# A change to a kernel

A Trainium2 kernel in Tile for eight cores. Each change is traced through the code before it is run; then its result is given, and at the end why.

## The inputs

From the reference program:

~~~python
D_MODEL = 1024
BATCH = 1
SEQ = 512
DEPTH = 2
GRID_W = 64
CTX_LEN = 256
N_MIXERS = 2
N_ATTN_LAYERS = (DEPTH + 1) // 2
N_SSM_LAYERS = DEPTH // 2
EPS = 1e-6
HEAD_DIM = 64
N_HEADS = D_MODEL // HEAD_DIM
N_KV_HEADS = N_HEADS // 4
Q_PER_KV = N_HEADS // N_KV_HEADS
Q_DIM = N_HEADS * HEAD_DIM
QKV_DIM = (N_HEADS + 2 * N_KV_HEADS) * HEAD_DIM
WINDOW = 128
BLOCK = 128
ROPE_FREQS = HEAD_DIM // 4
ROPE_BASE = 10000.0
D_INNER = 2 * D_MODEL
SSM_HEAD_DIM = 64
SSM_HEADS = D_INNER // SSM_HEAD_DIM
SSM_GROUPS = 8
HEADS_PER_GROUP = SSM_HEADS // SSM_GROUPS
D_STATE = 128
D_CONV = 3
CHUNK = 128
CONV_DIM = D_INNER + 2 * SSM_GROUPS * D_STATE
IN_PROJ_DIM = D_INNER + CONV_DIM + 2 * SSM_HEADS
D_FF = ((8 * D_MODEL // 3 + 255) // 256) * 256
kernel_name = "hybrid_swa_ssd_diffusion_trunk"
F32 = jnp.float32
~~~

## The kernel

This version passes the check below. Parts that the changes do not touch are left out, as marked.

~~~python
import numpy as np
import ml_dtypes
from concourse import mybir
import concourse.bass as bass
BF = mybir.dt.bfloat16
F32 = mybir.dt.float32
I32 = mybir.dt.int32
AF = mybir.ActivationFunctionType
OP = mybir.AluOpType
AX = mybir.AxisListType
G8 = [list(range(8))]
ALL = ("core_a", "core_b", "hbm")
EPS = 1e-6
def input_shard_spec():
    return {
        "ada_w": (None, None, ALL),
        "ada_b": (None, ALL),
        "attn_w_o": (None, None, ALL),
        "ssm_w_out": (None, ALL, None),
        "ffn_w_gate": (None, None, ALL),
        "ffn_w_up": (None, None, ALL),
        "ffn_w_down": (None, ALL, None),
    }
def _consts():
# ... lines 25 to 34 left out
    P = np.zeros((128, 128))
# ... lines 36 to 46 left out
    row, col = t // 64, t % 64
# ... lines 48 to 60 left out
    sel = np.zeros((128, 4, 64))
# ... lines 62 to 70 left out
    return np.concatenate(list(parts.values()), axis=1).astype(ml_dtypes.bfloat16), off
def kernel(tc, ins, outs):
    nc = tc.nc
    V, A, PE, PL, SP = nc.vector, nc.scalar, nc.tensor, nc.gpsimd, nc.sync
    arr, off = _consts()
    cdram = nc.inline_tensor(arr, name="kconsts")
    NC_ = arr.shape[1]
    pid = nc.partition_id()
    ds = bass.ds
    with tc.sbuf_pool(name="sb", bufs=1) as sb, tc.sbuf_pool(name="wk", bufs=2) as wk, \
            tc.psum_pool(name="ps", bufs=4) as ps, tc.psum_pool(name="ps2", bufs=2) as ps2:
        def pb(shape, dt=F32):
            return ps.tile(shape, dt, name="b", tag="b")
        def pb2(shape, dt=F32):
            return ps2.tile(shape, dt, name="s2", tag="s2")
        def mm(out, l, r, start=True, stop=True, sk=False):
            PE.matmul(out, lhsT=l, rhs=r, start=start, stop=stop, skip_group_check=sk)
        def rsqrt_newton(y, x, tmp, iters=2):
            V.tensor_scalar(y.bitcast(I32), x.bitcast(I32), 1, None, OP.logical_shift_right)
            V.tensor_scalar(y.bitcast(I32), y.bitcast(I32), -1, 0x5F3759DF, OP.mult, OP.add)
            for _ in range(iters):
                V.scalar_tensor_tensor(tmp, y, -0.5, y, OP.mult, OP.mult)
                V.tensor_tensor(tmp, tmp, x, OP.mult)
                V.scalar_tensor_tensor(y, tmp, 1.5, y, OP.add, OP.mult)
        evac_i = [0]
        def evac(out, in_):
            evac_i[0] += 1
            if evac_i[0] % 2:
                A.copy(out, in_)
            else:
                V.tensor_copy(out, in_)
        xt = wk.tile([96, 1024], BF, name="xt", tag="junk", bufs=3)
        SP.dma_start(out=xt[0:64, :], in_=ins["x"][0, ds(pid * 64, 64), :])
        SP.dma_start(out=xt[64:96, :], in_=ins["ctx"][0, ds(pid * 32, 32), :])
        c16 = sb.tile([16, 128], BF, name="c16")
        SP.dma_start(out=c16[0:8, :], in_=ins["c"][0, :].rearrange("(k p) -> k p", p=128))
        SP.dma_start(out=c16[8:16, :], in_=ins["c_ctx"][:].rearrange("(k p) -> k p", p=128))
        cst = sb.tile([128, NC_], BF, name="cst")
        A.dma_start(out=cst[:], in_=cdram[:, :])
        def C(k, n=None):
            o, w = off[k]
            return cst[:, o:o + (n or w)]
        ident = C("ident")
        ada = [wk.tile([128, 8, 768], BF, name=f"ada{l}", tag="hh", bufs=3) for l in range(2)]
        SP.dma_start(out=ada[0][:], in_=ins["ada_w"][0].rearrange("(k p) n -> p k n", p=128))
        rows = sb.tile([62, 128], BF, name="rows")
        A.dma_start(out=rows[0:6, :], in_=ins["ada_b"][0, :].rearrange("(k p) -> k p", p=128))
        A.dma_start(out=rows[6:12, :], in_=ins["ada_b"][1, :].rearrange("(k p) -> k p", p=128))
        for i, (nm, l) in enumerate([("norm_mix_g", 0), ("norm_ffn_g", 0), ("norm_mix_g", 1), ("norm_ffn_g", 1)]):
            A.dma_start(out=rows[12 + 8 * i:20 + 8 * i, :], in_=ins[nm][l, :].rearrange("(k p) -> k p", p=128))
        cw, cb = ins["ssm_conv_w"], ins["ssm_conv_b"]
        for tap in range(3):
            r0 = 44 + 4 * tap
            A.dma_start(out=rows[r0:r0 + 2, :], in_=cw[0, tap, ds(pid * 256, 256)].rearrange("(k p) -> k p", p=128))
            A.dma_start(out=rows[r0 + 2:r0 + 3, :], in_=cw[0, tap, ds(pid * 128 + 2048, 128)].unsqueeze(0))
            A.dma_start(out=rows[r0 + 3:r0 + 4, :], in_=cw[0, tap, ds(pid * 128 + 3072, 128)].unsqueeze(0))
        A.dma_start(out=rows[56:58, :], in_=cb[0, ds(pid * 256, 256)].rearrange("(k p) -> k p", p=128))
        A.dma_start(out=rows[58:59, :], in_=cb[0, ds(pid * 128 + 2048, 128)].unsqueeze(0))
        A.dma_start(out=rows[59:60, :], in_=cb[0, ds(pid * 128 + 3072, 128)].unsqueeze(0))
        A.dma_start(out=rows[60:62, :], in_=ins["ssm_norm_g"][0, ds(pid * 256, 256)].rearrange("(k p) -> k p", p=128))
        cbrow = sb.tile([1, 384], BF, name="cbrow")
        A.dma_start(out=cbrow[:, 0:256], in_=cb[0:1, ds(pid * 256, 256)])
        A.dma_start(out=cbrow[:, 256:384], in_=cb[0:1, ds(pid * 128 + 2048, 128)])
        small = sb.tile([128, 32], BF, name="small")
        A.dma_start(out=small[:, 0:2], in_=ins["attn_sinks"][0, ds(pid * 2, 2)].partition_broadcast(128))
        for d in range(2):
            A.dma_start(out=small[:, 4 + 4 * d:8 + 4 * d], in_=ins["ssm_dt_bias"][0, d, ds(pid * 4, 4)].partition_broadcast(128))
            A.dma_start(out=small[:, 12 + 4 * d:16 + 4 * d], in_=ins["ssm_A_log"][0, d, ds(pid * 4, 4)].partition_broadcast(128))
        A.dma_start(out=small[:, 20:24], in_=ins["ssm_D"][0, ds(pid * 4, 4)].partition_broadcast(128))
        gfb = sb.tile([64, 1024], BF, name="gfb")
        A.dma_start(out=gfb[:], in_=ins["final_norm_g"][:].partition_broadcast(64))
        wqkv = ins["attn_w_qkv"][0]
        kp = lambda ap: ap.rearrange("(k p) n -> p k n", p=128)
        kvh = pid // 2
        xo = sb.tile([128, 6, 128], BF, name="xo")
        SP.dma_start(out=xo[:, 0:2, :], in_=ins["ctx"][0, :, ds(pid * 128, 128)].rearrange("(t p) d -> p t d", p=128))
        SP.dma_start(out=xo[:, 2:6, :], in_=ins["x"][0, :, ds(pid * 128, 128)].rearrange("(t p) d -> p t d", p=128))
        wq = sb.tile([128, 8, 128], BF, name="wq")
        wkd = sb.tile([128, 8, 2, 64], BF, name="wkd")
        wv = sb.tile([128, 8, 64], BF, name="wv")
        SP.dma_start(out=wq[:], in_=kp(wqkv[:, ds(pid * 128, 128)]))
        for u in range(2):
            SP.dma_start(out=wkd[:, :, u, :], in_=kp(wqkv[:, ds(kvh * 64 + 1024, 64)]))
        SP.dma_start(out=wv[:], in_=kp(wqkv[:, ds(kvh * 64 + 1280, 64)]))
        wo = sb.tile([128, 8, 128], BF, name="wo")
        SP.dma_start(out=wo[:], in_=kp(ins["attn_w_o"][0]))
        wg, wu, wd = [], [], []
        def alloc_ffn(l):
            wg.append(wk.tile([128, 8, 352], BF, name=f"wg{l}", tag="wg", bufs=1))
            wu.append(wk.tile([128, 8, 352], BF, name=f"wu{l}", tag="wu", bufs=1))
            wd.append(wk.tile([128, 3, 1024], BF, name=f"wd{l}", tag="wd", bufs=1))
        def load_ffn(l):
            alloc_ffn(l)
            SP.dma_start(out=wg[l][:], in_=kp(ins["ffn_w_gate"][l]))
            SP.dma_start(out=wu[l][:], in_=kp(ins["ffn_w_up"][l]))
            SP.dma_start(out=wd[l][:, 0:2, :], in_=ins["ffn_w_down"][l, 0:256, :].rearrange("(k p) n -> p k n", p=128))
            SP.dma_start(out=wd[l][0:96, 2, :], in_=ins["ffn_w_down"][l, 256:352, :])
        load_ffn(0)
        SP.dma_start(out=ada[1][:], in_=ins["ada_w"][1].rearrange("(k p) n -> p k n", p=128))
        win = ins["ssm_w_in"][0]
        wx = sb.tile([128, 8, 4, 128], BF, name="wx")
        wz = sb.tile([128, 8, 264], BF, name="wz")
        wdt = sb.tile([128, 8, 64], BF, name="wdt")
        SP.dma_start(out=wx[:, :, 0:2, :].rearrange("p k a b -> p k (a b)"), in_=kp(win[:, ds(pid * 256 + 2048, 256)]))
        SP.dma_start(out=wx[:, :, 2, :], in_=kp(win[:, ds(pid * 128 + 4096, 128)]))
        SP.dma_start(out=wx[:, :, 3, :], in_=kp(win[:, ds(pid * 128 + 5120, 128)]))
        SP.dma_start(out=wz[:, :, 0:256], in_=kp(win[:, ds(pid * 256, 256)]))
        SP.dma_start(out=wdt[:], in_=kp(win[:, 6144:6208]))
        wout = sb.tile([128, 2, 1024], BF, name="wout")
        SP.dma_start(out=wout[:], in_=ins["ssm_w_out"][0].rearrange("(k p) n -> p k n", p=128))
        load_ffn(1)
        junk = wk.tile([128, 1024], BF, name="junk", tag="junk", bufs=3)
        st = sb.tile([128, 8], F32, name="st")
        A.activation(junk[0:96, :], xt[:], AF.Square, accum_out=st[0:96, 0:1])
        V.tensor_scalar(st[0:96, 1:2], st[0:96, 0:1], 1.0 / 1024, EPS, OP.mult, OP.add)
        rsqrt_newton(st[0:96, 2:3], st[0:96, 1:2], st[0:96, 3:4], 3)
        xh = wk.tile([96, 1024], BF, name="xh", tag="junk", bufs=3)
        V.tensor_scalar(xh[:], xt[:], st[0:96, 2:3], None, OP.mult)
        xg_m = sb.tile([128, 8, 96], BF, name="xg_m")
        pT = pb([128, 8, 96], BF)
# ... lines 191 to 193 left out
        xg = wk.tile([128, 8, 768], BF, name="xg", tag="hh", bufs=3)
        def gather(out, msg, stream, pat="R p f -> S p R f"):
            with tc.collective(replica_groups=G8, shared_outs=[out], sems=1, stream=stream) as cc:
                (r,) = cc.sems
                inc = cc.remote_dma_broadcast_einops(out, msg, remote_sem=r, repeat=pat)
                cc.wait_inc(r, inc, acquire=[out])
        def alltoall(out, msg, stream, pat="R p S f -> S p R f"):
            with tc.collective(replica_groups=G8, shared_outs=[out], sems=1, stream=stream) as cc:
                (r,) = cc.sems
                inc = cc.remote_dma_broadcast_einops(out, msg, remote_sem=r, rearrange=pat)
                cc.wait_inc(r, inc, acquire=[out])
        gather(xg[:], xg_m[:].rearrange("p k t -> p (k t)"), "a")
        pT = pb([128, 78], BF)
        PE.transpose(pT[:, 62:78], c16[:], ident[0:16, 0:16])
        PE.transpose(pT[:, 0:62], rows[:], ident[0:62, 0:62])
        scT = sb.tile([128, 16], BF, name="scT")
        A.activation(scT[:], pT[:, 62:78], AF.Silu)
        cols = sb.tile([128, 62], F32, name="cols")
        V.tensor_copy(cols[:], pT[:, 0:62])
        mods, own = [], []
        for l in range(2):
            pm = pb([128, 6, 2])
# ... lines 216 to 219 left out
            mo = sb.tile([128, 12], F32, name=f"mo{l}")
            V.tensor_tensor(mo[:].rearrange("p (j s) -> p j s", s=2), pm[:],
                            cols[:, 6 * l:6 * l + 6].unsqueeze(2).to_broadcast([128, 6, 2]), OP.add)
            mf = sb.tile([128, 8, 12], F32, name=f"mf{l}")
            gather(mf[:], mo[:], "m")
            mods.append(mf[:].rearrange("p r (j s) -> p (r j) s", s=2))
            ow = sb.tile([128, 6, 2], F32, name=f"own{l}")
            V.tensor_copy(ow[:], mf[:].rearrange("p r (j s) -> p (r j s)", s=2).rearrange("p (m d s) -> p m d s", m=6, s=2)[:, :, ds(pid, 1), :].rearrange("p m o s -> p (m o) s"))
            own.append(ow)
        gown = sb.tile([128, 4], F32, name="gown")
        V.tensor_copy(gown[:], cols[:, 12:44].rearrange("p (m d) -> p m d", d=8)[:, :, ds(pid, 1)].rearrange("p m o -> p (m o)"))
        Aown = sb.tile([128, 3, 2], F32, name="Aown")
        for i, (l, m, g) in enumerate([(0, 4, 1), (1, 1, 2), (1, 4, 3)]):
            V.tensor_scalar(Aown[:, i, :], own[l][:, m, :], 1.0, gown[:, g:g + 1], OP.add, OP.mult)
        A0 = sb.tile([128, 8, 2], F32, name="A0")
        V.scalar_tensor_tensor(A0[:], mods[0][:, 8:16, :], 1.0, cols[:, 12:20].unsqueeze(2).to_broadcast([128, 8, 2]), OP.add, OP.mult)
        res = sb.tile([128, 768], F32, name="res0")
        for t0, t1 in ((0, 4), (4, 6)):
            pT = pb([128, t1 - t0, 128], BF)
            for t in range(t0, t1):
                PE.transpose(pT[:, t - t0, :], xo[:, t, :], ident)
            V.tensor_copy(res[:, 128 * t0:128 * t1], pT[:].rearrange("p a b -> p (a b)"))
        hT0 = wk.tile([128, 8, 768], BF, name="hT0", tag="hh", bufs=3)
        xgv = xg[:].rearrange("p r (k t) -> p r k t", k=8)
        for k in range(8):
            V.tensor_scalar(hT0[:, k, 0:256].rearrange("p (r t) -> p r t", r=8), xgv[:, :, k, 64:96],
                            A0[:, k, 1:2], mods[0][:, k, 1:2], OP.mult, OP.add)
        for k in range(8):
            V.tensor_scalar(hT0[:, k, 256:768].rearrange("p (r t) -> p r t", r=8), xgv[:, :, k, 0:64],
                            A0[:, k, 0:1], mods[0][:, k, 0:1], OP.mult, OP.add)
        qT = sb.tile([128, 768], BF, name="qT")
        kT = sb.tile([128, 768], BF, name="kT")
        vt = sb.tile([128, 6, 64], BF, name="vt")
        def vproj(t):
            p = pb([128, 64])
            for k in range(8):
                mm(p[:], hT0[:, k, 128 * t:128 * t + 128], wv[:, k, :], k == 0, k == 7)
            evac(vt[:, t, :], p[:])
        for wt, dst in ((wkd, kT), (wq, qT)):
            p = pb([128, 256])
            for k in range(8):
                l = wt[:, k, :, :].rearrange("p a b -> p (a b)") if wt is wkd else wt[:, k, :]
                mm(p[:], l, hT0[:, k, 0:256], k == 0, k == 7)
            evac(dst[:, 0:256], p[:])
        for t in range(2):
            vproj(t)
        for wt, dst in ((wkd, kT), (wq, qT)):
            p = pb([128, 512])
            for k in range(8):
                l = wt[:, k, :, :].rearrange("p a b -> p (a b)") if wt is wkd else wt[:, k, :]
                mm(p[:], l, hT0[:, k, 256:768], k == 0, k == 7)
            raw = wk.tile([128, 512], BF, name="raw", tag="k1", bufs=4)
            A.copy(raw[:], p[:])
            p2 = pb([128, 512])
            mm(p2[:], C("rot"), raw[:])
            t1 = wk.tile([128, 512], BF, name="ropet", tag="k1", bufs=4)
# ... lines 276 to 280 left out
        nsink = sb.tile([128, 2], F32, name="nsink")
        V.tensor_scalar(nsink[:], small[:, 0:2], -1.0, None, OP.mult)
        sinkf = sb.tile([128, 2], F32, name="sinkf")
        V.tensor_copy(sinkf[:], small[:, 0:2])
        streams = [(0, 256), (256, 256), (512, 256)]
        oTs = [sb.tile([128, n], BF, name=f"oT{i}") for i, (_, n) in enumerate(streams)]
        rcv_o = []
        def attn_block(tq, oT, col):
            kts = [0, 1]
            masks = {}
            if tq >= 2:
                n = tq - 2
                for b in (n - 1, n, n + 1):
                    if 0 <= b < 4:
                        kts.append(2 + b)
                        if b == n - 1:
                            masks[2 + b] = "nlo"
                        elif b == n + 1:
                            masks[2 + b] = "nhi"
            W = 128 * len(kts)
            mx = wk.tile([128, 8], F32, name="mx", tag="mx")
            pr = wk.tile([128, 2, 640], BF, name="pr", tag="pr", bufs=3)
            sps = []
            for h in range(2):
                S = pb2([128, 1024])
                hp = slice(64 * h, 64 * h + 64)
                qs = qT[hp, 128 * tq:128 * tq + 128]
                mm(S[:, 0:256], qs, kT[hp, 0:256])
                for j, kt in enumerate(kts[2:]):
                    o = S[:, 256 + 128 * j:384 + 128 * j]
                    m = masks.get(kt)
                    mm(o, qs, kT[hp, 128 * kt:128 * kt + 128], True, m is None)
                    if m:
                        mm(o, ident, C(m), False, True)
                V.reduce_max(mx[:, h:h + 1], S[:, 0:W], axis=AX.X)
                sps.append(S)
            nm = mx[:, 2:4]
            V.scalar_tensor_tensor(nm, mx[:, 0:2], -0.125, nsink[:], OP.mult, OP.min)
            V.tensor_tensor(mx[:, 6:8], nm, sinkf[:], OP.add)
            es = wk.tile([128, 2], F32, name="es", tag="es")
            A.activation(es[:], mx[:, 6:8], AF.Exp)
            for h in range(2):
                A.activation(pr[:, h, 0:W], sps[h][:, 0:W], AF.Exp, bias=nm[:, h:h + 1], scale=0.125, accum_out=mx[:, 4 + h:5 + h])
            rc = wk.tile([128, 2], F32, name="rc", tag="rc")
            V.tensor_tensor(rc[:], mx[:, 4:6], es[:], OP.add)
            V.reciprocal(rc[:], rc[:])
            po = pb([128, 2, 64])
            for h in range(2):
                pT = pb([128, 640], BF)
                for j in range(len(kts)):
                    PE.transpose(pT[:, 128 * j:128 * j + 128], pr[:, h, 128 * j:128 * j + 128], ident)
                prT = wk.tile([128, 640], BF, name="prT", tag="k1", bufs=4)
                evac(prT[:, 0:W], pT[:, 0:W])
                for j, kt in enumerate(kts):
                    mm(po[:, h, :], prT[:, 128 * j:128 * j + 128], vt[:, kt, :], j == 0, j == len(kts) - 1)
            ob = wk.tile([128, 2, 64], BF, name="ob", tag="ob")
            V.tensor_tensor(ob[:], po[:], rc[:].unsqueeze(2).to_broadcast([128, 2, 64]), OP.mult)
            pT = pb([128, 128], BF)
            PE.transpose(pT[:], ob[:].rearrange("p a b -> p (a b)"), ident)
            evac(oT[:, col:col + 128], pT[:])
        for si, (s0, n) in enumerate(streams):
            for t in range(n // 128):
                attn_block(s0 // 128 + t, oTs[si], 128 * t)
            r = wk.tile([128, 8, 256], BF, name="rcvo", tag="rcv", bufs=6)
            gather(r[:], oTs[si][:], si)
            rcv_o.append(r)
        def norm_send(x, n, ai, s, stream):
            nt = n // 128
            msgf = wk.tile([128, 130], F32, name="nmsg", tag="nmsg", bufs=3)
            msg = msgf[:].bitcast(BF)
            V.tensor_scalar(msg[:, 0:n], x, Aown[:, ai, s:s + 1], None, OP.mult)
            sq = wk.tile([128, 256], BF, name="sq", tag="sq")
            A.activation(sq[:, 0:n], x, AF.Square)
            p = pb([128, 2])
            for j in range(nt):
                mm(p[:, j:j + 1], sq[:, 128 * j:128 * j + 128], C("ones", 1))
            V.tensor_copy(msgf[:, n // 2:n // 2 + nt], p[:, 0:nt])
            r = wk.tile([128, 8, 130], F32, name="rcvn", tag="rcv", bufs=6)
            gather(r[:, :, 0:n // 2 + nt], msgf[:, 0:n // 2 + nt], stream)
            return r
        def norm_recv(r, n, sh, hT, c0):
            nt = n // 128
            sm = wk.tile([128, 8], F32, name="nsm", tag="nsm", bufs=3)
# ... lines 364 to 368 left out
            dg = wk.tile([128, 256], BF, name="dg", tag="dg")
# ... lines 370 to 373 left out
            rb = wk.tile([128, 256], BF, name="rb", tag="rb")
# ... lines 375 to 378 left out
        KT = [128, 128, 96]
        def ffn_up(l, hT, c0, n):
            act = wk.tile([128, 3, 256], BF, name="act", tag="act", bufs=3)
            for ct in range(3):
                w = KT[ct]
                p = pb([128, 2, 256])
                for gi, wt in enumerate((wg[l], wu[l])):
                    for k in range(8):
                        mm(p[0:w, gi, 0:n], wt[:, k, 128 * ct:128 * ct + w], hT[:, k, c0:c0 + n], k == 0, k == 7)
                sg = wk.tile([128, 256], BF, name="sg", tag="sg", bufs=3)
                A.activation(sg[0:w, 0:n], p[0:w, 0, 0:n], AF.Silu)
                V.tensor_tensor(act[0:w, ct, 0:n], p[0:w, 1, 0:n], sg[0:w, 0:n], OP.mult)
            return act
        def rowpar(lhs, rhs, kn, n, stream):
            msg = wk.tile([128, 8, 256], BF, name="amsg", tag="amsg", bufs=2)
            for s2 in range(4):
                p = pb([128, 2, 256])
                for u in range(2):
                    S = 2 * s2 + u
                    for k in range(kn):
                        mm(p[:, u, 0:n], lhs(k, S), rhs(k), k == 0, k == kn - 1)
                evac(msg[:, 2 * s2:2 * s2 + 2, 0:n], p[:, :, 0:n])
            r = wk.tile([128, 8, 256], BF, name="rcva", tag="rcv", bufs=6)
            alltoall(r[:, :, 0:n], msg[:, :, 0:n], stream)
            return r
        def reduce8(r, n):
            p = pb([128, n])
            for R in range(8):
                mm(p[:], ident, r[:, R, 0:n], R == 0, R == 7)
            return p
        def axpy(dst, p, g, x):
            V.scalar_tensor_tensor(dst, p, g, x, OP.mult, OP.add)
        x1 = x2 = res
        hT1 = wk.tile([128, 8, 768], BF, name="hT1", tag="hh", bufs=3)
        hT2 = wk.tile([128, 8, 768], BF, name="hT2", tag="hh", bufs=3)
        rn1, rn2 = [], []
        SRC = [1, 0, 0]
        for si, (s0, n) in enumerate(streams):
# ... lines 417 to 422 left out
        for si, (s0, n) in enumerate(streams):
# ... lines 424 to 426 left out
        for si, (s0, n) in enumerate(streams):
            p = reduce8(ra[si], n)
            axpy(x2[:, s0:s0 + n], p[:], own[0][:, 5, SRC[si]:SRC[si] + 1], x1[:, s0:s0 + n])
            rn2.append(norm_send(x2[:, s0:s0 + n], n, 1, SRC[si], si))
        dtb = sb.tile([128, 8], F32, name="dtb")
        V.tensor_copy(dtb[:], small[:, 4:12])
        Aneg = sb.tile([128, 8], F32, name="Aneg")
        A.activation(Aneg[:], small[:, 12:20], AF.Exp)
        V.tensor_scalar(Aneg[:], Aneg[:], -1.0, None, OP.mult)
        Df = sb.tile([128, 4], F32, name="Df")
        V.tensor_copy(Df[:], small[:, 20:24])
        Did = sb.tile([128, 4, 128], BF, name="Did")
        for h in range(4):
            V.tensor_scalar(Did[:, h, :], ident, Df[:, h:h + 1], None, OP.mult)
        dgw = sb.tile([128, 3, 4, 128], BF, name="dgw")
        for tap in range(3):
            for t in range(4):
                V.tensor_scalar(dgw[:, tap, t, :], ident, cols[:, 44 + 4 * tap + t:45 + 4 * tap + t], None, OP.mult)
        V.tensor_copy(wz[:, :, 256:264].rearrange("p k (d h) -> p k d h", d=2),
                      wdt[:].rearrange("p k (d h) -> p k d h", d=2)[:, :, :, ds(pid * 4, 4)])
        uT = sb.tile([128, 4, 514], BF, name="uT")
        uC = sb.tile([128, 3, 258], BF, name="uC")
# ... lines 449 to 452 left out
        DT = sb.tile([128, 6, 8], F32, name="DT")
        ab = sb.tile([128, 2, 6, 4], BF, name="ab")
        szs = [sb.tile([128, 256], BF, name=f"sz{c}") for c in range(4)]
        xtm = sb.tile([128, 6, 384], BF, name="xtm")
        xd = sb.tile([128, 4, 2, 4, 64], BF, name="xd")
        def dt_calc(t0, nt, raws):
            x = wk.tile([128, 2, 8], F32, name="dtx", tag="dtx")
            for i, p in enumerate(raws):
                V.tensor_tensor(x[:, i, :], p, dtb[:], OP.add)
            e = wk.tile([128, 2, 8], F32, name="dte", tag="dte")
            V.scalar_tensor_tensor(e[:], x[:], -1.0, x[:], OP.mult, OP.max)
            A.activation(e[:], e[:], AF.Exp, scale=-1.0)
            A.activation(e[:], e[:], AF.Ln, bias=1.0)
            d = DT[:, t0:t0 + nt, :]
            V.scalar_tensor_tensor(d, x[:], 0.0, e[:], OP.max, OP.add)
            V.tensor_tensor(ab[:, :, t0:t0 + nt, :].rearrange("p d t h -> p t d h"), d.rearrange("p t (d h) -> p t d h", d=2),
                            Aneg[:].rearrange("p (d h) -> p d h", d=2).unsqueeze(1).to_broadcast([128, nt, 2, 4]), OP.mult)
        def decays(t0, nt, chained):
# ... lines 471 to 486 left out
            E = wk.tile([128, 6, 2, 4], F32, name="E", tag="E", bufs=3)
            A.activation(E[:], p[:], AF.Exp)
            w = wk.tile([128, 2, 2, 4], F32, name="wgt", tag="wgt", bufs=3)
            V.tensor_tensor(w[:], DT[:, t0:t0 + nt, :].rearrange("p t (d h) -> p t d h", d=2),
                            E[:, 2:4, :, :].rearrange("p d t h -> p t d h"), OP.mult)
            return E, w
        def conv_tm(u, o, t):
            p = pb([128, 384])
            mm(p[:], C("ones")[0:1, 0:128], cbrow[:], True, False, True)
            for ti in range(3):
                for tap in range(3):
                    mm(p[:, 128 * ti:128 * ti + 128], u[:, ti, o + tap:o + tap + 128], dgw[:, tap, ti, :], False, ti == 2 and tap == 2, True)
            A.activation(xtm[:, t, :], p[:], AF.Silu)
        def scale_x(out, t, w):
            V.tensor_tensor(out, xtm[:, t, 0:256].rearrange("p (h q) -> p h q", h=4).unsqueeze(1).to_broadcast([128, 2, 4, 64]),
                            w.unsqueeze(3).to_broadcast([128, 2, 4, 64]), OP.mult)
# ... lines 503 to 519 left out
        for t in range(2):
            xs = wk.tile([128, 2, 4, 64], BF, name="xs", tag="xs", bufs=3)
            scale_x(xs[:], t, w[:, t])
            mm(ph[:], xtm[:, t, 256:384], xs[:].rearrange("p d h q -> p (d h q)"), t == 0, t == 1)
        hbf = sb.tile([128, 2, 4, 4, 64], BF, name="hbf")
# ... lines 525 to 545 left out
        BC = sb.tile([128, 2, 512], BF, name="BC")
        for i in range(2):
            p = pb([128, 512])
            for tap in range(3):
                mm(p[:], dgw[:, tap, 2 + i, :], uT[:, 2 + i, tap:tap + 512], tap == 0, tap == 2)
            A.activation(BC[:, i, :], p[:], AF.Silu, bias=cols[:, 58 + i:59 + i])
        for c in range(4):
# ... lines 553 to 557 left out
        Sst = sb.tile([128, 4, 512], BF, name="Sst")
        for c in range(4):
            xs = wk.tile([128, 2, 4, 64], BF, name="xs", tag="xs", bufs=3)
# ... lines 561 to 570 left out
        yT = sb.tile([128, 2, 512], BF, name="yT")
        m2 = cst[:, off["le"][0]:off["le"][0] + 256].rearrange("p (d i) -> p d i", d=2)
        ry = []
        for c in range(4):
            t = 2 + c
            RA = wk.tile([128, 2, 4, 128], BF, name="RA", tag="pr", bufs=3)
# ... lines 577 to 582 left out
            Gm = wk.tile([128, 4, 128], BF, name="Gm", tag="k1", bufs=4)
# ... lines 584 to 586 left out
            CB = wk.tile([128, 2, 128], BF, name="CB", tag="CB")
            V.tensor_tensor(CB[:], m2, pc[:].unsqueeze(1).to_broadcast([128, 2, 128]), OP.mult)
            M = wk.tile([128, 2, 4, 128], BF, name="M", tag="pr", bufs=3)
# ... lines 590 to 594 left out
            t1 = wk.tile([128, 2, 4, 64], BF, name="t1", tag="k1", bufs=4)
# ... lines 596 to 605 left out
            yg = wk.tile([128, 256], BF, name="yg", tag="yg")
            V.tensor_tensor(yg[:], py[:], szs[c][:], OP.mult)
            ss = wk.tile([128, 4], F32, name="yss", tag="yss")
            jk = wk.tile([128, 256], BF, name="jk", tag="jk")
# ... lines 610 to 614 left out
            for u in range(2):
                PE.transpose(pT[:, u, :], yg[:, 128 * u:128 * u + 128], ident)
            for u in range(2):
                A.activation(yT[:, u, 128 * c:128 * c + 128], pT[:, u, :], AF.Copy, scale=cols[:, 60 + u:61 + u])
            if c % 2:
                hf = c // 2
                ry.append(rowpar(lambda k, S: wout[:, k, 128 * S:128 * S + 128], lambda k: yT[:, k, 256 * hf:256 * hf + 256], 2, 256, 1 + hf))
        rn3 = []
        for hf in range(2):
            p = reduce8(ry[hf], 256)
            axpy(x3[:, 256 * hf:256 * hf + 256], p[:], own[1][:, 2, 0:1], x2[:, 256 + 256 * hf:512 + 256 * hf])
            rn3.append(norm_send(x3[:, 256 * hf:256 * hf + 256], 256, 2, 0, 1 + hf))
        wd1g = wd[1]
        pg = pb2([128, 1024])
        for k in range(8):
            dgl = wk.tile([128, 128], BF, name="dgl", tag="dgl")
            V.tensor_scalar(dgl[:], ident, mods[1][:, 40 + k, 0:1], None, OP.mult)
            mm(pg[:, 128 * k:128 * k + 128], C("ones"), dgl[:])
        g2r = wk.tile([128, 1024], BF, name="g2r", tag="junk", bufs=3)
        A.copy(g2r[:], pg[:])
        for k in range(3):
            V.tensor_tensor(wd1g[0:KT[k], k, :], wd[1][0:KT[k], k, :], g2r[0:KT[k], :], OP.mult)
        dsel = sb.tile([128, 8, 128], BF, name="dsel")
        PL.memset(dsel[:], 0.0)
        V.tensor_copy(dsel[:, ds(pid, 1), :], ident.unsqueeze(1))
        x3b = sb.tile([128, 512], BF, name="x3b")
        hT3 = wk.tile([128, 8, 768], BF, name="hT3", tag="hh", bufs=3)
        rf = [wk.tile([128, 2, 1024], BF, name=f"rf{i}", tag="rcv", bufs=6) for i in range(2)]
        for hf in range(2):
# ... lines 644 to 646 left out
            msg = wk.tile([128, 2, 1024], BF, name="fmsg", tag="amsg", bufs=2)
            for tt in range(2):
                p = pb2([128, 1024])
                for q in range(2):
                    o = p[:, 512 * q:512 * q + 512]
                    mm(o, x3b[:, 256 * hf + 128 * tt:256 * hf + 128 * tt + 128], dsel[:, 4 * q:4 * q + 4, :].rearrange("p a b -> p (a b)"), True, False)
                    for k in range(3):
                        mm(o, act[0:KT[k], k, 128 * tt:128 * tt + 128], wd1g[0:KT[k], k, 512 * q:512 * q + 512], False, k == 2)
                    evac(msg[:, tt, 512 * q:512 * q + 512], o)
            alltoall(rf[hf][:].rearrange("p a b -> p (a b)"), msg[:].rearrange("p a b -> p (a b)"), 1 + hf, "R (S p) f -> S (R p) f")
        pf = pb2([64, 1024])
        for q in range(2):
            for c in range(4):
                mm(pf[:, 512 * q:512 * q + 512], C("sel")[:, 64 * c:64 * c + 64], rf[c // 2][:, c % 2, 512 * q:512 * q + 512], c == 0, c == 3)
        fs = sb.tile([64, 4], F32, name="fs")
        jk = wk.tile([128, 1024], BF, name="junk", tag="junk", bufs=3)
        A.activation(jk[0:64, :], pf[:], AF.Square, accum_out=fs[:, 0:1])
        V.tensor_scalar(fs[:, 1:2], fs[:, 0:1], 1.0 / 1024, EPS, OP.mult, OP.add)
        rsqrt_newton(fs[:, 2:3], fs[:, 1:2], fs[:, 3:4])
        ob = sb.tile([64, 1024], BF, name="obf")
        V.scalar_tensor_tensor(ob[:], pf[:], fs[:, 2:3], gfb[:], OP.mult, OP.mult)
        ov = outs[0][0].rearrange("(c r p) d -> c p r d", c=4, r=8)
        for q in range(2):
            og = wk.tile([64, 8, 512], BF, name="og", tag="hh", bufs=3)
# ... lines 671 to 674 left out
~~~

## The check

Each version is built for the chip and then run in the instruction-level simulator with its race detector on. The run must end, and the outputs must be finite and agree with the reference within bounds. A version can fail by a data race, a semaphore race, a deadlock, NaN or inf, wrong values, a read of memory that it has not written, or a refusal by the build. The simulator fills memory that was never written with NaN and refuses most reads of bytes that still belong to an earlier tile. Tile gives a tile its slot at its first write; tiles of one tag take their slots in the order in which the code first writes them, while other ready work may be reordered; a deadlock over slots is found when the kernel is built.

## Change 1, to the kernel above

~~~diff
--- before.py
+++ after.py
@@ -78,11 +78,9 @@
     pid = nc.partition_id()
     ds = bass.ds
     with tc.sbuf_pool(name="sb", bufs=1) as sb, tc.sbuf_pool(name="wk", bufs=2) as wk, \
-            tc.psum_pool(name="ps", bufs=4) as ps, tc.psum_pool(name="ps2", bufs=2) as ps2:
+            tc.psum_pool(name="ps", bufs=8) as ps:
         def pb(shape, dt=F32):
             return ps.tile(shape, dt, name="b", tag="b")
-        def pb2(shape, dt=F32):
-            return ps2.tile(shape, dt, name="s2", tag="s2")
         def mm(out, l, r, start=True, stop=True, sk=False):
             PE.matmul(out, lhsT=l, rhs=r, start=start, stop=stop, skip_group_check=sk)
         def rsqrt_newton(y, x, tmp, iters=2):
@@ -99,60 +97,49 @@
                 A.copy(out, in_)
             else:
                 V.tensor_copy(out, in_)
+        ones1 = sb.tile([128, 2], F32, name="ones1")
+        V.memset(ones1[:], 0.0)
+        A.activation(ones1[:, 1:2], ones1[:, 0:1], AF.Silu)
         xt = wk.tile([96, 1024], BF, name="xt", tag="junk", bufs=3)
         SP.dma_start(out=xt[0:64, :], in_=ins["x"][0, ds(pid * 64, 64), :])
         SP.dma_start(out=xt[64:96, :], in_=ins["ctx"][0, ds(pid * 32, 32), :])
         c16 = sb.tile([16, 128], BF, name="c16")
-        SP.dma_start(out=c16[0:8, :], in_=ins["c"][0, :].rearrange("(k p) -> k p", p=128))
-        SP.dma_start(out=c16[8:16, :], in_=ins["c_ctx"][:].rearrange("(k p) -> k p", p=128))
+        A.dma_start(out=c16[0:8, :], in_=ins["c"][0, :].rearrange("(k p) -> k p", p=128))
+        A.dma_start(out=c16[8:16, :], in_=ins["c_ctx"][:].rearrange("(k p) -> k p", p=128))
+        idt = sb.tile([128, 128], BF, name="idt")
+        A.dma_start(out=idt[:], in_=cdram[:, 0:128])
         cst = sb.tile([128, NC_], BF, name="cst")
-        A.dma_start(out=cst[:], in_=cdram[:, :])
         def C(k, n=None):
             o, w = off[k]
             return cst[:, o:o + (n or w)]
-        ident = C("ident")
+        ident = idt[:]
         ada = [wk.tile([128, 8, 768], BF, name=f"ada{l}", tag="hh", bufs=3) for l in range(2)]
-        SP.dma_start(out=ada[0][:], in_=ins["ada_w"][0].rearrange("(k p) n -> p k n", p=128))
-        rows = sb.tile([62, 128], BF, name="rows")
-        A.dma_start(out=rows[0:6, :], in_=ins["ada_b"][0, :].rearrange("(k p) -> k p", p=128))
-        A.dma_start(out=rows[6:12, :], in_=ins["ada_b"][1, :].rearrange("(k p) -> k p", p=128))
-        for i, (nm, l) in enumerate([("norm_mix_g", 0), ("norm_ffn_g", 0), ("norm_mix_g", 1), ("norm_ffn_g", 1)]):
-            A.dma_start(out=rows[12 + 8 * i:20 + 8 * i, :], in_=ins[nm][l, :].rearrange("(k p) -> k p", p=128))
+        for q in range(2):
+            SP.dma_start(out=ada[0][:, 4 * q:4 * q + 4, :], in_=ins["ada_w"][0, 512 * q:512 * q + 512, :].rearrange("(k p) n -> p k n", p=128))
+        rows = sb.tile([44, 128], BF, name="rows")
+        rows2 = sb.tile([18, 128], BF, name="rows2")
+        A.dma_start(out=rows[0:12, :], in_=ins["ada_b"][:, :].rearrange("l (k p) -> (l k) p", p=128))
+        A.dma_start(out=rows[12:28, :], in_=ins["norm_mix_g"][:, :].rearrange("l (k p) -> (l k) p", p=128))
+        A.dma_start(out=rows[28:44, :], in_=ins["norm_ffn_g"][:, :].rearrange("l (k p) -> (l k) p", p=128))
         cw, cb = ins["ssm_conv_w"], ins["ssm_conv_b"]
-        for tap in range(3):
-            r0 = 44 + 4 * tap
-            A.dma_start(out=rows[r0:r0 + 2, :], in_=cw[0, tap, ds(pid * 256, 256)].rearrange("(k p) -> k p", p=128))
-            A.dma_start(out=rows[r0 + 2:r0 + 3, :], in_=cw[0, tap, ds(pid * 128 + 2048, 128)].unsqueeze(0))
-            A.dma_start(out=rows[r0 + 3:r0 + 4, :], in_=cw[0, tap, ds(pid * 128 + 3072, 128)].unsqueeze(0))
-        A.dma_start(out=rows[56:58, :], in_=cb[0, ds(pid * 256, 256)].rearrange("(k p) -> k p", p=128))
-        A.dma_start(out=rows[58:59, :], in_=cb[0, ds(pid * 128 + 2048, 128)].unsqueeze(0))
-        A.dma_start(out=rows[59:60, :], in_=cb[0, ds(pid * 128 + 3072, 128)].unsqueeze(0))
-        A.dma_start(out=rows[60:62, :], in_=ins["ssm_norm_g"][0, ds(pid * 256, 256)].rearrange("(k p) -> k p", p=128))
-        cbrow = sb.tile([1, 384], BF, name="cbrow")
-        A.dma_start(out=cbrow[:, 0:256], in_=cb[0:1, ds(pid * 256, 256)])
-        A.dma_start(out=cbrow[:, 256:384], in_=cb[0:1, ds(pid * 128 + 2048, 128)])
         small = sb.tile([128, 32], BF, name="small")
-        A.dma_start(out=small[:, 0:2], in_=ins["attn_sinks"][0, ds(pid * 2, 2)].partition_broadcast(128))
-        for d in range(2):
-            A.dma_start(out=small[:, 4 + 4 * d:8 + 4 * d], in_=ins["ssm_dt_bias"][0, d, ds(pid * 4, 4)].partition_broadcast(128))
-            A.dma_start(out=small[:, 12 + 4 * d:16 + 4 * d], in_=ins["ssm_A_log"][0, d, ds(pid * 4, 4)].partition_broadcast(128))
-        A.dma_start(out=small[:, 20:24], in_=ins["ssm_D"][0, ds(pid * 4, 4)].partition_broadcast(128))
         gfb = sb.tile([64, 1024], BF, name="gfb")
-        A.dma_start(out=gfb[:], in_=ins["final_norm_g"][:].partition_broadcast(64))
         wqkv = ins["attn_w_qkv"][0]
         kp = lambda ap: ap.rearrange("(k p) n -> p k n", p=128)
         kvh = pid // 2
         xo = sb.tile([128, 6, 128], BF, name="xo")
+        wq = sb.tile([128, 8, 128], BF, name="wq")
+        wk_ = sb.tile([128, 8, 64], BF, name="wk_")
+        wv = sb.tile([128, 8, 64], BF, name="wv")
+        wo = sb.tile([128, 8, 128], BF, name="wo")
+        wkd = sb.tile([128, 8, 128], BF, name="wkd")
+        SP.dma_start(out=wk_[:], in_=kp(wqkv[:, ds(kvh * 64 + 1024, 64)]))
+        SP.dma_start(out=wq[:], in_=kp(wqkv[:, ds(pid * 128, 128)]))
+        SP.dma_start(out=wv[:], in_=kp(wqkv[:, ds(kvh * 64 + 1280, 64)]))
+        SP.dma_start(out=cst[:], in_=cdram[:, :])
         SP.dma_start(out=xo[:, 0:2, :], in_=ins["ctx"][0, :, ds(pid * 128, 128)].rearrange("(t p) d -> p t d", p=128))
         SP.dma_start(out=xo[:, 2:6, :], in_=ins["x"][0, :, ds(pid * 128, 128)].rearrange("(t p) d -> p t d", p=128))
-        wq = sb.tile([128, 8, 128], BF, name="wq")
-        wkd = sb.tile([128, 8, 2, 64], BF, name="wkd")
-        wv = sb.tile([128, 8, 64], BF, name="wv")
-        SP.dma_start(out=wq[:], in_=kp(wqkv[:, ds(pid * 128, 128)]))
-        for u in range(2):
-            SP.dma_start(out=wkd[:, :, u, :], in_=kp(wqkv[:, ds(kvh * 64 + 1024, 64)]))
-        SP.dma_start(out=wv[:], in_=kp(wqkv[:, ds(kvh * 64 + 1280, 64)]))
-        wo = sb.tile([128, 8, 128], BF, name="wo")
+        SP.dma_start(out=small[:, 0:2], in_=ins["attn_sinks"][0, ds(pid * 2, 2)].partition_broadcast(128))
         SP.dma_start(out=wo[:], in_=kp(ins["attn_w_o"][0]))
         wg, wu, wd = [], [], []
         def alloc_ffn(l):
@@ -178,6 +165,20 @@
         SP.dma_start(out=wdt[:], in_=kp(win[:, 6144:6208]))
         wout = sb.tile([128, 2, 1024], BF, name="wout")
         SP.dma_start(out=wout[:], in_=ins["ssm_w_out"][0].rearrange("(k p) n -> p k n", p=128))
+        for tap in range(3):
+            r0 = 0
+            if True:
+                SP.dma_start(out=rows2[r0 + 4 * tap:r0 + 4 * tap + 2, :], in_=cw[0, tap, ds(pid * 256, 256)].rearrange("(k p) -> k p", p=128))
+                SP.dma_start(out=rows2[r0 + 4 * tap + 2:r0 + 4 * tap + 4, :],
+                             in_=cw[0, tap, 2048:4096].rearrange("(a c) -> a c", a=2)[:, ds(pid * 128, 128)])
+        SP.dma_start(out=rows2[12:14, :], in_=cb[0, ds(pid * 256, 256)].rearrange("(k p) -> k p", p=128))
+        SP.dma_start(out=rows2[14:16, :], in_=cb[0, 2048:4096].rearrange("(a c) -> a c", a=2)[:, ds(pid * 128, 128)])
+        SP.dma_start(out=rows2[16:18, :], in_=ins["ssm_norm_g"][0, ds(pid * 256, 256)].rearrange("(k p) -> k p", p=128))
+        for d in range(2):
+            SP.dma_start(out=small[:, 4 + 4 * d:8 + 4 * d], in_=ins["ssm_dt_bias"][0, d, ds(pid * 4, 4)].partition_broadcast(128))
+            SP.dma_start(out=small[:, 12 + 4 * d:16 + 4 * d], in_=ins["ssm_A_log"][0, d, ds(pid * 4, 4)].partition_broadcast(128))
+        SP.dma_start(out=small[:, 20:24], in_=ins["ssm_D"][0, ds(pid * 4, 4)].partition_broadcast(128))
+        SP.dma_start(out=gfb[:], in_=ins["final_norm_g"][:].partition_broadcast(64))
         load_ffn(1)
         junk = wk.tile([128, 1024], BF, name="junk", tag="junk", bufs=3)
         st = sb.tile([128, 8], F32, name="st")
@@ -203,13 +204,14 @@
                 inc = cc.remote_dma_broadcast_einops(out, msg, remote_sem=r, rearrange=pat)
                 cc.wait_inc(r, inc, acquire=[out])
         gather(xg[:], xg_m[:].rearrange("p k t -> p (k t)"), "a")
-        pT = pb([128, 78], BF)
-        PE.transpose(pT[:, 62:78], c16[:], ident[0:16, 0:16])
-        PE.transpose(pT[:, 0:62], rows[:], ident[0:62, 0:62])
+        pT = pb([128, 16], BF)
+        PE.transpose(pT[:], c16[:], ident[0:16, 0:16])
         scT = sb.tile([128, 16], BF, name="scT")
-        A.activation(scT[:], pT[:, 62:78], AF.Silu)
-        cols = sb.tile([128, 62], F32, name="cols")
-        V.tensor_copy(cols[:], pT[:, 0:62])
+        A.activation(scT[:], pT[:], AF.Silu)
+        pT = pb([128, 44], BF)
+        PE.transpose(pT[:], rows[:], ident[0:44, 0:44])
+        cols = sb.tile([128, 44], F32, name="cols")
+        V.tensor_copy(cols[:], pT[:])
         mods, own = [], []
         for l in range(2):
             pm = pb([128, 6, 2])
@@ -229,7 +231,7 @@
         gown = sb.tile([128, 4], F32, name="gown")
         V.tensor_copy(gown[:], cols[:, 12:44].rearrange("p (m d) -> p m d", d=8)[:, :, ds(pid, 1)].rearrange("p m o -> p (m o)"))
         Aown = sb.tile([128, 3, 2], F32, name="Aown")
-        for i, (l, m, g) in enumerate([(0, 4, 1), (1, 1, 2), (1, 4, 3)]):
+        for i, (l, m, g) in enumerate([(0, 4, 2), (1, 1, 1), (1, 4, 3)]):
             V.tensor_scalar(Aown[:, i, :], own[l][:, m, :], 1.0, gown[:, g:g + 1], OP.add, OP.mult)
         A0 = sb.tile([128, 8, 2], F32, name="A0")
         V.scalar_tensor_tensor(A0[:], mods[0][:, 8:16, :], 1.0, cols[:, 12:20].unsqueeze(2).to_broadcast([128, 8, 2]), OP.add, OP.mult)
@@ -239,14 +241,20 @@
             for t in range(t0, t1):
                 PE.transpose(pT[:, t - t0, :], xo[:, t, :], ident)
             V.tensor_copy(res[:, 128 * t0:128 * t1], pT[:].rearrange("p a b -> p (a b)"))
+        V.tensor_copy(wkd[:].rearrange("p k (u d) -> p k u d", u=2), wk_[:].unsqueeze(2).to_broadcast([128, 8, 2, 64]))
         hT0 = wk.tile([128, 8, 768], BF, name="hT0", tag="hh", bufs=3)
         xgv = xg[:].rearrange("p r (k t) -> p r k t", k=8)
+        def hscale(k, c0, n, t0, tn, si):
+            o = hT0[:, k, c0:c0 + n].rearrange("p (r t) -> p r t", r=8)
+            i = xgv[:, :, k, t0:t0 + tn]
+            if k % 2:
+                A.activation(o, i, AF.Identity, bias=mods[0][:, k, si:si + 1], scale=A0[:, k, si:si + 1])
+            else:
+                V.tensor_scalar(o, i, A0[:, k, si:si + 1], mods[0][:, k, si:si + 1], OP.mult, OP.add)
         for k in range(8):
-            V.tensor_scalar(hT0[:, k, 0:256].rearrange("p (r t) -> p r t", r=8), xgv[:, :, k, 64:96],
-                            A0[:, k, 1:2], mods[0][:, k, 1:2], OP.mult, OP.add)
+            hscale(k, 0, 256, 64, 32, 1)
         for k in range(8):
-            V.tensor_scalar(hT0[:, k, 256:768].rearrange("p (r t) -> p r t", r=8), xgv[:, :, k, 0:64],
-                            A0[:, k, 0:1], mods[0][:, k, 0:1], OP.mult, OP.add)
+            hscale(k, 256, 512, 0, 64, 0)
         qT = sb.tile([128, 768], BF, name="qT")
         kT = sb.tile([128, 768], BF, name="kT")
         vt = sb.tile([128, 6, 64], BF, name="vt")
@@ -258,7 +266,7 @@
         for wt, dst in ((wkd, kT), (wq, qT)):
             p = pb([128, 256])
             for k in range(8):
-                l = wt[:, k, :, :].rearrange("p a b -> p (a b)") if wt is wkd else wt[:, k, :]
+                l = wt[:, k, :]
                 mm(p[:], l, hT0[:, k, 0:256], k == 0, k == 7)
             evac(dst[:, 0:256], p[:])
         for t in range(2):
@@ -266,7 +274,7 @@
         for wt, dst in ((wkd, kT), (wq, qT)):
             p = pb([128, 512])
             for k in range(8):
-                l = wt[:, k, :, :].rearrange("p a b -> p (a b)") if wt is wkd else wt[:, k, :]
+                l = wt[:, k, :]
                 mm(p[:], l, hT0[:, k, 256:768], k == 0, k == 7)
             raw = wk.tile([128, 512], BF, name="raw", tag="k1", bufs=4)
             A.copy(raw[:], p[:])
@@ -298,29 +306,38 @@
                         elif b == n + 1:
                             masks[2 + b] = "nhi"
             W = 128 * len(kts)
-            mx = wk.tile([128, 8], F32, name="mx", tag="mx")
+            W1 = min(W, 512)
+            mx = wk.tile([128, 12], F32, name="mx", tag="mx", bufs=4)
             pr = wk.tile([128, 2, 640], BF, name="pr", tag="pr", bufs=3)
-            sps = []
+            Ss = [pb([128, W1])[:] for _ in range(2)]
+            Sx = [pb([128, 128])[:] for _ in range(2)] if W > 512 else None
             for h in range(2):
-                S = pb2([128, 1024])
                 hp = slice(64 * h, 64 * h + 64)
                 qs = qT[hp, 128 * tq:128 * tq + 128]
-                mm(S[:, 0:256], qs, kT[hp, 0:256])
+                mm(Ss[h][:, 0:256], qs, kT[hp, 0:256])
                 for j, kt in enumerate(kts[2:]):
-                    o = S[:, 256 + 128 * j:384 + 128 * j]
+                    o = Ss[h][:, 256 + 128 * j:384 + 128 * j] if j < 2 else Sx[h]
                     m = masks.get(kt)
                     mm(o, qs, kT[hp, 128 * kt:128 * kt + 128], True, m is None)
                     if m:
                         mm(o, ident, C(m), False, True)
-                V.reduce_max(mx[:, h:h + 1], S[:, 0:W], axis=AX.X)
-                sps.append(S)
+            for h in range(2):
+                V.reduce_max(mx[:, h:h + 1], Ss[h], axis=AX.X)
+            if Sx is not None:
+                for h in range(2):
+                    V.reduce_max(mx[:, 2 + h:3 + h], Sx[h], axis=AX.X)
+                V.tensor_tensor(mx[:, 0:2], mx[:, 0:2], mx[:, 2:4], OP.max)
             nm = mx[:, 2:4]
             V.scalar_tensor_tensor(nm, mx[:, 0:2], -0.125, nsink[:], OP.mult, OP.min)
             V.tensor_tensor(mx[:, 6:8], nm, sinkf[:], OP.add)
-            es = wk.tile([128, 2], F32, name="es", tag="es")
+            es = wk.tile([128, 2], F32, name="es", tag="es", bufs=4)
+            for h in range(2):
+                A.activation(pr[:, h, 0:W1], Ss[h][:, 0:W1], AF.Exp, bias=nm[:, h:h + 1], scale=0.125, accum_out=mx[:, 4 + h:5 + h])
+                if Sx is not None:
+                    A.activation(pr[:, h, 512:640], Sx[h], AF.Exp, bias=nm[:, h:h + 1], scale=0.125, accum_out=mx[:, 8 + h:9 + h])
             A.activation(es[:], mx[:, 6:8], AF.Exp)
-            for h in range(2):
-                A.activation(pr[:, h, 0:W], sps[h][:, 0:W], AF.Exp, bias=nm[:, h:h + 1], scale=0.125, accum_out=mx[:, 4 + h:5 + h])
+            if Sx is not None:
+                V.tensor_tensor(mx[:, 4:6], mx[:, 4:6], mx[:, 8:10], OP.add)
             rc = wk.tile([128, 2], F32, name="rc", tag="rc")
             V.tensor_tensor(rc[:], mx[:, 4:6], es[:], OP.add)
             V.reciprocal(rc[:], rc[:])
@@ -428,6 +445,13 @@
             p = reduce8(ra[si], n)
             axpy(x2[:, s0:s0 + n], p[:], own[0][:, 5, SRC[si]:SRC[si] + 1], x1[:, s0:s0 + n])
             rn2.append(norm_send(x2[:, s0:s0 + n], n, 1, SRC[si], si))
+        pT = pb([128, 18], BF)
+        PE.transpose(pT[:], rows2[:], ident[0:18, 0:18])
+        cols2 = sb.tile([128, 18], F32, name="cols2")
+        V.tensor_copy(cols2[:], pT[:])
+        dcb = sb.tile([128, 3, 128], BF, name="dcb")
+        for t in range(3):
+            V.tensor_scalar(dcb[:, t, :], ident, cols2[:, 12 + t:13 + t], None, OP.mult)
         dtb = sb.tile([128, 8], F32, name="dtb")
         V.tensor_copy(dtb[:], small[:, 4:12])
         Aneg = sb.tile([128, 8], F32, name="Aneg")
@@ -441,7 +465,7 @@
         dgw = sb.tile([128, 3, 4, 128], BF, name="dgw")
         for tap in range(3):
             for t in range(4):
-                V.tensor_scalar(dgw[:, tap, t, :], ident, cols[:, 44 + 4 * tap + t:45 + 4 * tap + t], None, OP.mult)
+                V.tensor_scalar(dgw[:, tap, t, :], ident, cols2[:, 4 * tap + t:4 * tap + t + 1], None, OP.mult)
         V.tensor_copy(wz[:, :, 256:264].rearrange("p k (d h) -> p k d h", d=2),
                       wdt[:].rearrange("p k (d h) -> p k d h", d=2)[:, :, :, ds(pid * 4, 4)])
         uT = sb.tile([128, 4, 514], BF, name="uT")
@@ -492,7 +516,7 @@
             return E, w
         def conv_tm(u, o, t):
             p = pb([128, 384])
-            mm(p[:], C("ones")[0:1, 0:128], cbrow[:], True, False, True)
+            mm(p[:], C("ones"), dcb[:].rearrange("p t i -> p (t i)"), True, False, True)
             for ti in range(3):
                 for tap in range(3):
                     mm(p[:, 128 * ti:128 * ti + 128], u[:, ti, o + tap:o + tap + 128], dgw[:, tap, ti, :], False, ti == 2 and tap == 2, True)
@@ -548,7 +572,7 @@
             p = pb([128, 512])
             for tap in range(3):
                 mm(p[:], dgw[:, tap, 2 + i, :], uT[:, 2 + i, tap:tap + 512], tap == 0, tap == 2)
-            A.activation(BC[:, i, :], p[:], AF.Silu, bias=cols[:, 58 + i:59 + i])
+            A.activation(BC[:, i, :], p[:], AF.Silu, bias=cols2[:, 14 + i:15 + i])
         for c in range(4):
             conv_tm(uT, 128 * c, 2 + c)
         pS = []
@@ -615,7 +639,7 @@
             for u in range(2):
                 PE.transpose(pT[:, u, :], yg[:, 128 * u:128 * u + 128], ident)
             for u in range(2):
-                A.activation(yT[:, u, 128 * c:128 * c + 128], pT[:, u, :], AF.Copy, scale=cols[:, 60 + u:61 + u])
+                A.activation(yT[:, u, 128 * c:128 * c + 128], pT[:, u, :], AF.Copy, scale=cols2[:, 16 + u:17 + u])
             if c % 2:
                 hf = c // 2
                 ry.append(rowpar(lambda k, S: wout[:, k, 128 * S:128 * S + 128], lambda k: yT[:, k, 256 * hf:256 * hf + 256], 2, 256, 1 + hf))
@@ -625,13 +649,14 @@
             axpy(x3[:, 256 * hf:256 * hf + 256], p[:], own[1][:, 2, 0:1], x2[:, 256 + 256 * hf:512 + 256 * hf])
             rn3.append(norm_send(x3[:, 256 * hf:256 * hf + 256], 256, 2, 0, 1 + hf))
         wd1g = wd[1]
-        pg = pb2([128, 1024])
+        pgs = [pb([128, 512]) for _ in range(2)]
         for k in range(8):
             dgl = wk.tile([128, 128], BF, name="dgl", tag="dgl")
             V.tensor_scalar(dgl[:], ident, mods[1][:, 40 + k, 0:1], None, OP.mult)
-            mm(pg[:, 128 * k:128 * k + 128], C("ones"), dgl[:])
+            mm(pgs[k // 4][:, 128 * (k % 4):128 * (k % 4) + 128], C("ones"), dgl[:])
         g2r = wk.tile([128, 1024], BF, name="g2r", tag="junk", bufs=3)
-        A.copy(g2r[:], pg[:])
+        for q in range(2):
+            A.copy(g2r[:, 512 * q:512 * q + 512], pgs[q][:])
         for k in range(3):
             V.tensor_tensor(wd1g[0:KT[k], k, :], wd[1][0:KT[k], k, :], g2r[0:KT[k], :], OP.mult)
         dsel = sb.tile([128, 8, 128], BF, name="dsel")
@@ -646,25 +671,28 @@
             act = ffn_up(1, hT3, 256 * hf, 256)
             msg = wk.tile([128, 2, 1024], BF, name="fmsg", tag="amsg", bufs=2)
             for tt in range(2):
-                p = pb2([128, 1024])
                 for q in range(2):
-                    o = p[:, 512 * q:512 * q + 512]
+                    p = pb([128, 512])
+                    o = p[:]
                     mm(o, x3b[:, 256 * hf + 128 * tt:256 * hf + 128 * tt + 128], dsel[:, 4 * q:4 * q + 4, :].rearrange("p a b -> p (a b)"), True, False)
                     for k in range(3):
                         mm(o, act[0:KT[k], k, 128 * tt:128 * tt + 128], wd1g[0:KT[k], k, 512 * q:512 * q + 512], False, k == 2)
                     evac(msg[:, tt, 512 * q:512 * q + 512], o)
             alltoall(rf[hf][:].rearrange("p a b -> p (a b)"), msg[:].rearrange("p a b -> p (a b)"), 1 + hf, "R (S p) f -> S (R p) f")
-        pf = pb2([64, 1024])
+        pf = [pb([64, 512]) for _ in range(2)]
         for q in range(2):
             for c in range(4):
-                mm(pf[:, 512 * q:512 * q + 512], C("sel")[:, 64 * c:64 * c + 64], rf[c // 2][:, c % 2, 512 * q:512 * q + 512], c == 0, c == 3)
+                mm(pf[q][:], C("sel")[:, 64 * c:64 * c + 64], rf[c // 2][:, c % 2, 512 * q:512 * q + 512], c == 0, c == 3)
         fs = sb.tile([64, 4], F32, name="fs")
         jk = wk.tile([128, 1024], BF, name="junk", tag="junk", bufs=3)
-        A.activation(jk[0:64, :], pf[:], AF.Square, accum_out=fs[:, 0:1])
+        for q in range(2):
+            A.activation(jk[0:64, 512 * q:512 * q + 512], pf[q][:], AF.Square, accum_out=fs[:, q:q + 1])
+        V.tensor_tensor(fs[:, 0:1], fs[:, 0:1], fs[:, 1:2], OP.add)
         V.tensor_scalar(fs[:, 1:2], fs[:, 0:1], 1.0 / 1024, EPS, OP.mult, OP.add)
         rsqrt_newton(fs[:, 2:3], fs[:, 1:2], fs[:, 3:4])
         ob = sb.tile([64, 1024], BF, name="obf")
-        V.scalar_tensor_tensor(ob[:], pf[:], fs[:, 2:3], gfb[:], OP.mult, OP.mult)
+        for q in range(2):
+            V.scalar_tensor_tensor(ob[:, 512 * q:512 * q + 512], pf[q][:], fs[:, 2:3], gfb[:, 512 * q:512 * q + 512], OP.mult, OP.mult)
         ov = outs[0][0].rearrange("(c r p) d -> c p r d", c=4, r=8)
         for q in range(2):
             og = wk.tile([64, 8, 512], BF, name="og", tag="hh", bufs=3)
~~~

### Trace

1. The hunks, in order.
 - PSUM pools `ps` (4) and `ps2` (2) become `ps` with 8 buffers; `pb2` goes.
 - `ones1` [128,2] F32 is new, with a memset and a Silu on it.
 - `c16` moves to the A queue; `idt` [128,128] becomes `ident`; `cst` moves to SP; `ada[0]` loads in two halves.
 - `rows` is 44 high, `rows2` 18; `cbrow` goes; `small` and `gfb` loads move to SP; `wk_` feeds a flat `wkd`.
 - `pT` and `cols` shrink to 44; the `Aown` indices change.
 - `hscale` alternates V and A over `hT0`.
 - `attn_block` uses `Ss`/`Sx` tiles, a 12-column `mx`, and `bufs=4` for `mx` and `es`.
 - `cols2` and `dcb` are new; `dgw`, `conv_tm`, `BC` and `yT` read them.
 - `pgs`, the final FFN `p`, and `pf` become one-bank tiles; `fs` sums two halves.

2. PSUM size. Before: 4 one-bank tiles plus 2 of [128,1024] F32, 4096 B or two banks each, so 4 + 4 = 8 banks. After: 8 slots of one bank. The largest new tile is [128,512] F32 = 2048 B, exactly a bank; `pT` [128,8,96] BF is 1536 B. This fits the 8 × 2 KiB that the Trainium skill (PSUM) gives. Every printed `pb2` call has been rewritten.

3. Can the single tag starve? At tq=3 the block holds `Ss[0]`, `Sx[0]`, `Ss[1]`, `Sx[1]`, first written in that order: 4 slots. Their readers (`reduce_max`, then Exp) need no fifth PSUM tile. Then pT(h=0), `po`, pT(h=1) are first written; `po` is held across one pT. The final `ob` transpose follows the read of `po`. The peak that one block must hold is 4 of 8. `pgs` and `pf` hold 2 each, and their readers need nothing later in the tag. Tiles formerly in the four-slot tag have twice the slots. No cycle appears.

4. Attention widths. tq=0: `kts=[0,1]`, W=256, W1=256, `Sx` is None. tq=2: n=0, blocks 0 and 1, W=512, `Sx` None. tq=3: blocks 0,1,2, W=640, W1=512; j=0 writes 256:384, j=1 384:512, j=2 goes to `Sx[h]`, carrying mask "nhi". tq=5: n=3, blocks 2 and 3, W=512. So every column of `Ss[h]` is written before its reduce, and `pr` gets 0:512 and 512:640 before five transposes. Each later `start=True` clears bits of the bank, but earlier groups there have already stopped; a mask matmul directly follows its own opening matmul. No partial sum is cut.

5. Does `nm = mx[:, 2:4]` collide with the `Sx` maxima at 2+h? The `OP.max` reads 2:4 into 0:2, and the following `scalar_tensor_tensor` overwrites 2:4 only afterwards. With `Sx` None, nothing reads 2:4 before `nm` writes it. Sums use 4:6 and 8:10, the shifted sink 6:8; column 9 lies inside 12. The add of 8:10 is guarded by the same `Sx` test. The same-engine read-after-write is ordered by Tile's semaphores, since these are ordinary tile accesses.

6. Row packing. `ada_b` is sharded 6144/8 = 768 wide, 6 rows per layer, so 0:12 keeps l-major order. Norm rows are now mix0 12:20, mix1 20:28, ffn0 28:36, ffn1 36:44. `gown` columns are therefore mix0, mix1, ffn0, ffn1. (0,4,2) takes ffn0, (1,1,1) mix1, (1,4,3) ffn1: the new order demands the index swap. `A0` reads 12:20, mix0, as before. The question of a forgotten consumer closes: the printed `cols` reads past 43 (`dgw`, `BC`, `yT`) all moved.

7. `rows2`. Tap 0 writes 0:2 and 2:4, tap 1 4:8, tap 2 8:12. The view `[2048:4096]` as `(a c)` with a=2 gives 2048+128·pid and 3072+128·pid, the old addresses. Bias is 12:16, norm 16:18, so all 18 rows are written before the transpose. `dgw` reads 4·tap+t, at most 11; `BC` 14 and 15 (B and C, formerly 58 and 59); `yT` 16 and 17 (formerly 60 and 61).

8. The bias matmul: `dcb[:, t, :]` is the identity scaled by `cols2[:,12+t]`, t=0..2. All-ones with K=128 gives each token row the bias of that channel, as the one-row `cbrow` did. C("ones") is used at width 128 in the `pg` code. Output is 384 columns, 1536 B, with `start=True` over all of them, so later taps accumulate.

9. SP queue order. `load_ffn(1)` reuses bufs=1 slots, so its loads wait for layer 0's last use of them. `rows2`, `small` and `gfb` are written before `load_ffn(1)`. `small[:,0:2]`, read by `nsink`, and `cst`, first read for "rot", come earlier still. A semaphore wait on each DMA is Tile's.

10. `ident` is now `cdram[:, 0:128]`. That equals C("ident") only if the identity has offset 0 in `_consts`; the lines giving the order are left out, so no judgement is made. All 128 columns are written before any transpose.

11. `wkd`: `wk_` [128,8,64] is broadcast to [128,8,2,64] and written by V as (u d), giving 128 columns with the two copies side by side, the old layout. The copy stands before both K projections. The branch on `wt is wkd` is no longer needed, since both weights index as `wt[:, k, :]`.

12. `hscale`: k=0 on V, k=1 on A, ..., k=7 on A. Identity computes scale·in+bias, with scale `A0[:,k,si]` and bias `mods[0][:,k,si]`, both [128,1] F32; the Trainium skill (ScalarE) allows such pointer operands. Context uses t0=64, tn=32, si=1 for 256 columns; x uses 0, 64, si=0 for 512. The slices are disjoint. In tag `hh`, first writes remain ada0, ada1, xg, hT0, and hT0 follows the last use of ada0.

13. Tail. `pgs[k // 4]`: k=0..3 into the first, 4..7 into the second at offsets 0..384; two copies fill `g2r`. `pf[q]` takes four matmuls, all 512 columns. `fs[:,0]` and `fs[:,1]` get the two sums; they are added into column 0, then column 1 is overwritten. The final multiply has one PSUM input per instruction, as VectorE requires.

14. `ones1`: memset covers both columns, then Silu reads column 0 and writes column 1; nothing else reads it. SBUF growth is about 1.7 KB per partition (`wk_` 1024, `idt` 256, another row tile 256, `mx` and `es` copies; `dcb` and `cbrow` are 768 each). The total cannot be formed, because `cst` width is left out.

15. Weighing: no printed line gives a race, cycle, unwritten read or wrong index. The riskiest new access is the shared use of `mx[:, 2:4]`, closed by the `OP.max` that consumes it before `nm` is written. The residual doubts are the identity's offset and the unsummed space. The forecast is a pass.

Verdict before the run: it passes the check (chance of passing: 87 in 100).

### Result

The version passed the check.

## Why change 1 passed

A near version failed with a data race:

~~~text
concourse.bass_interp.WorkerRaceCondition: Worker process crashed during simulation: 1 (exit code 1), 2 (exit code 1), 3 (exit code 1), 4 (exit code 1), 5 (exit code 1), 6 (exit code 1), 7 (exit code 1), 8 (exit code 1)
[cut]
~~~

From that version to this one:

~~~diff
--- before.py
+++ after.py
@@ -310,10 +310,6 @@
             mx = wk.tile([128, 12], F32, name="mx", tag="mx", bufs=4)
             pr = wk.tile([128, 2, 640], BF, name="pr", tag="pr", bufs=3)
-            if tq < 2:
-                S0 = pb([128, 2, 256])
-                Ss = [S0[:, 0, :], S0[:, 1, :]]
-            else:
-                Ss = [pb([128, 512])[:] for _ in range(2)]
-            Sx = pb([128, 2, 128]) if W > 512 else None
+            Ss = [pb([128, W1])[:] for _ in range(2)]
+            Sx = [pb([128, 128])[:] for _ in range(2)] if W > 512 else None
             for h in range(2):
                 hp = slice(64 * h, 64 * h + 64)
@@ -321,16 +317,14 @@
                 mm(Ss[h][:, 0:256], qs, kT[hp, 0:256])
                 for j, kt in enumerate(kts[2:]):
-                    o = Ss[h][:, 256 + 128 * j:384 + 128 * j] if j < 2 else Sx[:, h, :]
+                    o = Ss[h][:, 256 + 128 * j:384 + 128 * j] if j < 2 else Sx[h]
                     m = masks.get(kt)
                     mm(o, qs, kT[hp, 128 * kt:128 * kt + 128], True, m is None)
                     if m:
                         mm(o, ident, C(m), False, True)
-            if tq < 2:
-                V.reduce_max(mx[:, 0:2], S0[:], axis=AX.X)
-            else:
+            for h in range(2):
+                V.reduce_max(mx[:, h:h + 1], Ss[h], axis=AX.X)
+            if Sx is not None:
                 for h in range(2):
-                    V.reduce_max(mx[:, h:h + 1], Ss[h][:, 0:W1], axis=AX.X)
-            if Sx is not None:
-                V.reduce_max(mx[:, 2:4], Sx[:], axis=AX.X)
+                    V.reduce_max(mx[:, 2 + h:3 + h], Sx[h], axis=AX.X)
                 V.tensor_tensor(mx[:, 0:2], mx[:, 0:2], mx[:, 2:4], OP.max)
             nm = mx[:, 2:4]
@@ -341,5 +335,5 @@
                 A.activation(pr[:, h, 0:W1], Ss[h][:, 0:W1], AF.Exp, bias=nm[:, h:h + 1], scale=0.125, accum_out=mx[:, 4 + h:5 + h])
                 if Sx is not None:
-                    A.activation(pr[:, h, 512:640], Sx[:, h, :], AF.Exp, bias=nm[:, h:h + 1], scale=0.125, accum_out=mx[:, 8 + h:9 + h])
+                    A.activation(pr[:, h, 512:640], Sx[h], AF.Exp, bias=nm[:, h:h + 1], scale=0.125, accum_out=mx[:, 8 + h:9 + h])
             A.activation(es[:], mx[:, 6:8], AF.Exp)
             if Sx is not None:
~~~

The easiest place to break was the score code. `hp = slice(64 * h, 64 * h + 64)` gives head 0 SBUF partitions 0-63 and head 1 partitions 64-127, so their K=64 matmuls run in different row tiles of TensorE.

The deciding rule is on the Trainium skill's PSUM page: different row tiles may not access one bank at the same time, and software must order them. Queue order alone does not do that.

The line that keeps it right is `Ss = [pb([128, W1])[:] for _ in range(2)]`, with the matching `Sx` list: each head owns a tile, hence a bank, and at most four are live per block.

The near version put both heads in `S0 = pb([128, 2, 256])` (2048 B, one bank) for `tq < 2`, and in `Sx = pb([128, 2, 128])` (1024 B, one bank) at tq 3 and 4. It stopped with `WorkerRaceCondition` in workers 1 to 8. The cut message names no pair; likely it is the two `mm(Ss[h][:, 0:256], ...)` writes at tq 0. The `Sx` pair alone was not run.

In the kernel before the change, a separate `S = pb2([128, 1024])` for each head gave the same protection. On a chip, not run; the page measured error 1004 for such writes, at four or more fp32 columns per matmul.

The trace in hindsight. The forecast was right. Recounted: eight one-bank slots; tq 3 and 4 hold four score tiles; W is 256, 512 or 640; growth before padding is 1024 + 256 + 256 + 128 + 16 + 8 = 1688 B.

The decisive fact was half reached: step 3 lists four separate score tiles, but only as a slot count, and step 4 tests the bank only for cleared bits. Neither notes that the heads use different row tiles. Step 15 names `mx[:, 2:4]` as riskiest instead.

Step 10 rested on left-out lines for the identity's offset, and step 14 on an unformed space total; the pass settles both doubts for this build.

To carry over. When a change repacks PSUM score tiles of heads that sit on different SBUF partition halves, check that matmuls from different row tiles of one tiling mode never share a bank × quadrant, even at disjoint columns, unless something beyond queue order separates them.
